# Two-layer hybrid network of gated recurrence, sparse attention, retention and memory cross-attention

A Trainium2 kernel in Tile, and a series of changes to it. Each change is traced through the code, then its result is given.

The kernel keeps the hidden state as eight `self.h` tiles and runs each layer's blocks mostly on tiles with features on the partitions. Most projections are matmuls on high and low parts (`acc_fm`) into one-bank PSUM tiles. ScalarE and VectorE then drain the results, and with GpSimd gate and normalise them, mostly in `[128, 512]` slots of tag `"a"`. In `first`, a generator `first_fill` holds part of the projections, the compressed-attention steps and the output gates; each `self.pump()` in `hgrn_mix` and `nsa_pairs` advances it to its next `yield`, so the code's write order follows the pump count. The framework derives the waits between conflicting accesses from the order in which the code accesses each tile.

## The inputs

The reference program's inputs, by name, type and shape:

~~~text
x: float32 [1, 512, 1024]
p: float32 [2, 1, 512, 256]
norm_g: float32 [2, 1024]
w_in: float32 [2, 1024, 4376]
hgrn_lb: float32 [2, 512]
hgrn_onorm_g: float32 [2, 128]
nsa_qnorm_g: float32 [2, 64]
nsa_knorm_g: float32 [2, 3, 64]
cmp_pe: float32 [2, 2, 32, 64]
cmp_w1: float32 [2, 2, 2048, 128]
cmp_w2: float32 [2, 2, 128, 64]
w_out: float32 [2, 1024, 1024]
ple_norm_g: float32 [2, 1024]
w_pg: float32 [2, 1024, 1024]
w_pp: float32 [2, 256, 1024]
mem_2: float32 [1, 256, 1024]
norm_mix_2: float32 [2, 1024]
w_in_2: float32 [2, 1024, 5888]
conv_w_2: float32 [2, 3, 256]
w_a_out_2: float32 [2, 256, 1024]
ret_gn_2: float32 [2, 512]
w_b_out_2: float32 [2, 512, 1024]
sg_ln_2: float32 [2, 256]
sg_w_2: float32 [2, 4, 128, 128]
sg_b_2: float32 [2, 4, 128]
w_c_out_2: float32 [2, 256, 1024]
w_o_2: float32 [2, 1024, 1024]
norm_xa_2: float32 [2, 1024]
norm_mem_2: float32 [2, 1024]
xa_q_2: float32 [2, 1024, 1024]
xa_k_2: float32 [2, 1024, 1024]
xa_v_2: float32 [2, 1024, 1024]
xa_o_2: float32 [2, 1024, 1024]
norm_ffn_2: float32 [2, 1024]
w1_2: float32 [2, 1024, 2816]
w3_2: float32 [2, 1024, 2816]
w2_2: float32 [2, 2816, 1024]
final_norm_2: float32 [1024]
~~~

## The kernel

This version passes the check below. Parts that the changes do not touch are left out, as marked.

~~~python
import numpy as np
from contextlib import ExitStack
import concourse.bass as bass
import concourse.tile as tile
from concourse import mybir
from concourse._compat import with_exitstack
FT = mybir.dt.float32
FR = mybir.dt.float32r
BF = mybir.dt.bfloat16
U8 = mybir.dt.uint8
AF = mybir.ActivationFunctionType
OP = mybir.AluOpType
AX = mybir.AxisListType.X
L = 2
T = 512
D = 1024
KT = 8
TT = 4
M = 256
EPS = 1e-6
FGROUPS = (8, 7, 7)
FOFF = (0, 8, 15)
HF, HI, HQ = 512, 1024, 0
HGO, HZ = 1536, 2048
NQ = 2560
KCM, VCM, KSL, VSL, KWN, VWN = 3072, 3200, 3328, 3456, 3584, 3712
NG, NZ = 3840, 3864
PAIR = np.concatenate([np.r_[j * 64:(j + 1) * 64, (j + 4) * 64:(j + 5) * 64] for j in range(4)])
GCOL = np.array([b * 8 + hd * 4 + j for j in range(4) for b in range(3) for hd in range(2)])
RDIM = np.concatenate([np.r_[0:16, 32:48], np.r_[16:32, 48:64]])
RPERM = np.concatenate([h * 64 + RDIM for h in range(4)])
# ... lines 32 to 68 left out
def fm(w):
    k, n = w.shape
    return w.reshape(k // 128, 128, n).transpose(1, 0, 2).reshape(128, -1)
def w_arrays(a):
    w1, w2 = a["w_in"], a["w_in_2"]
    def cols(l, c, n=128):
        return w1[l][:, c:c + n]
# ... lines 76 to 105 left out
        def c2(nm, n, perm=None):
            w = w2[l][:, W2_IN[nm]:W2_IN[nm] + n]
            return w if perm is None else w[:, perm]
# ... lines 109 to 138 left out
LEVELS = (64, 32, 16, 8, 4, 2, 1)
def consts():
# ... lines 141 to 167 left out
    c["ncos"], c["nsin"] = np.tile(cos, (2, 1)), np.tile(sin, (2, 1))
# ... lines 169 to 175 left out
    c["rcos"], c["rsin"] = np.tile(cos, (2, 1)), np.tile(sin, (2, 1))
# ... lines 177 to 185 left out
CORDER = ("ident", "causal", "cmask", "lm", "lt", "lmask", "blk2", "ncos", "nsin",
          "rcos", "rsin", "decay", "zeta", "xi", "cd", "tril")
CWIDTH = dict(ident=128, causal=128, cmask=256, lm=1024, lt=128, lmask=896, blk2=2,
              ncos=512, nsin=512, rcos=512, rsin=512, decay=512, zeta=4, xi=256, cd=2, tril=128)
COFF = {}
# ... lines 191 to 194 left out
CTOTAL = _o
PORDER = (("norm_g", 8), ("ple", 8), ("nmix", 8), ("nxa", 8), ("nmem", 8), ("nffn", 8), ("onorm", 1), ("qg", 1),
          ("kg", 3), ("pe", 64), ("cw2", 128), ("conv", 6), ("rgn", 4))
POFF = {}
# ... lines 199 to 203 left out
PTOTAL = _o + 8
def params(a):
    def colw(v):
        return v.reshape(-1, 128).T
    def two(v):
        return np.concatenate([v, v])[:, None]
    out = []
    for nm, _ in PORDER:
        for l in range(L):
# ... lines 213 to 222 left out
            elif nm == "pe":
                out.append(np.concatenate([np.tile(a["cmp_pe"][l, s].T, (2, 1)) for s in range(2)], axis=1))
# ... lines 225 to 232 left out
def tiles_t(x):
    return np.ascontiguousarray(x.T.reshape(-1, 128, x.shape[0]).transpose(1, 0, 2))
# ... lines 235 to 258 left out
class Norm:
    def __init__(self, k, n=T, wait=1):
        self.k, self.n, self.acc, self.done = k, n, k.nacc, 0
        if wait is not None:
            k.mid = [lambda: None] * wait + [lambda: self.to(1), lambda: self.to(2)]
    def to(self, step):
        if self.done < 1 <= step:
            self.rc_ = self.k.norm_cols(self.acc, self.n)
            self.done = 1
        if self.done < 2 <= step:
            self.rs_ = self.k.norm_rows(self.rc_, self.n)
            self.done = 2
    def get(self, i):
        self.to(i)
        return self.rs_ if i == 2 else self.rc_[:, :, 0]
    rs = property(lambda self: self.get(2))
    rc = property(lambda self: self.get(1))
class Kern:
    def __init__(self, ctx, tc, w, x, p, mem, prm, cst, sgw, rows, out):
        self.tc, self.nc = tc, tc.nc
        self.w, self.x, self.p, self.mem, self.prm_d, self.cst_d, self.sgw_d, self.rows_d, self.out = w, x, p, mem, prm, cst, sgw, rows, out
        pool = lambda name, **k: ctx.enter_context(tc.tile_pool(name=name, **k))
# ... lines 281 to 292 left out
    def slot(self, name="a", dt=FT):
        return self.ap.tile([128, 512], dt, name=name, tag="a", bufs=self.NSLOT)
    def yslot(self, name="y", dt=FR):
        return self.ap.tile([128, 512], dt, name=name, tag="a", bufs=self.NSLOT)
    def small(self, shape, name="sm", dt=FT, bufs=8):
        return self.sp.tile(shape, dt, name=name, tag=f"{name}", bufs=bufs)
    LIN, XB = 2, 6
    def lin_bank(self):
        return self.ps.tile([128, 512], FT, name="lin_" + self.lname, tag="lin", bufs=self.LIN)
    def tm_bank(self):
        if self.LIN >= 4:
            return self.lin_bank()
        return self.ps.tile([128, 512], FT, name="lin_" + self.lname, tag="xb", bufs=self.XB)
    def xbank(self, name="xb"):
        return self.ps.tile([128, 512], FT, name=name, tag="xb", bufs=self.XB)
    NSLOT = 44
    RAW, HLB = 4, 2
    def load_ahead(self, upto, parts=1):
        while self.dma_i < min(len(self.plan), upto):
            i = self.dma_i
            key, n = self.plan[i]
            t = self.wp.tile([128, 1024], FT, name="wraw", tag="wraw", bufs=self.RAW)
# ... lines 315 to 321 left out
    def load_to(self, upto):
        for _ in self.load_ahead(upto):
            pass
    def ahead(self):
        with self.tc.high_priority(offset=None if self.wi else 0):
            self._ahead()
    def _ahead(self):
        self.load_to(self.wi + self.RAW + 1)
        while self.split_i < min(self.dma_i, self.wi + self.HLB):
# ... lines 331 to 336 left out
            h = self.wp.tile([128, 1024], FR, name="whi", tag="whi", bufs=self.HLB)
            lo = self.wp.tile([128, 1024], FR, name="wlo", tag="wlo", bufs=self.HLB)
# ... lines 339 to 344 left out
    def chunk(self, key, shape):
        self.ahead()
        i = self.wi
        assert self.plan[i][0] == key, (self.plan[i], key)
        self.wi += 1
        self.lname = f"{key[0]}{key[1]}"
        n = self.plan[i][1]
        f = lambda t: t[:, :n].rearrange("p (k c) -> p k c", c=shape)
        if key[0] == "cw1":
            return f(self.raw.pop(i))
        h, lo = self.hl.pop(i)
        return f(h), f(lo)
    fill = iter(())
    def pump(self, n=1):
        for _ in range(n):
            next(self.fill, None)
    mid = []
    def tick(self):
        if self.mid:
            self.mid.pop(0)()
    def acc_fm(self, ps, wh, wl, xs, n=T, first=True, last=True):
        mm = self.nc.tensor.matmul
        for k, (xh, xl) in enumerate(xs):
            a, b = first and k == 0, last and k == len(xs) - 1
            mm(ps[:, :n], lhsT=wh[:, k, :], rhs=xh[:, :n], start=a, stop=False)
            mm(ps[:, :n], lhsT=wh[:, k, :], rhs=xl[:, :n], start=False, stop=False)
            mm(ps[:, :n], lhsT=wl[:, k, :], rhs=xh[:, :n], start=False, stop=b)
    def lin_steps(self, key, xs, n=T):
        wh, wl = self.chunk(key, 128)
        ps = self.lin_bank()
        h = len(xs) // 2
        self.acc_fm(ps, wh[:, :h], wl[:, :h], xs[:h], n, last=False)
        self.tick()
        yield
        self.acc_fm(ps, wh[:, h:], wl[:, h:], xs[h:], n, first=False)
        self.tick()
        return ps
    def lin_fm(self, key, xs, n=T):
        steps = self.lin_steps(key, xs, n)
        try:
            while True:
                next(steps)
        except StopIteration as e:
            return e.value
    def lin_tm(self, keys, ncol, xs, ntt=TT):
        mm = self.nc.tensor.matmul
        self.lname = keys[0][0] + str(keys[0][1])
# ... lines 392 to 405 left out
        return pss
    def split(self, src, name="y", scale=None):
        h, lo = self.yslot(name + "h"), self.yslot(name + "l")
        self.nc.scalar.activation(h, src, AF.Copy)
        self.nc.vector.tensor_tensor(lo, src, h.bitcast(FT), op=OP.subtract)
        return h, lo
    def norm_begin(self, g):
        self.ng, self.nacc, self.xs = g, None, []
    def norm_sq(self, k):
        self.sumsq(self.h[k], k == 0, 512, k >= 5)
    def norm_tile(self, k):
        nc = self.nc
        h, g = self.h[k], self.ng[:, k:k + 1]
        xh = self.ap.tile([128, 512], FR, name="xh", tag="xh", bufs=8)
        xl = self.ap.tile([128, 512], FR, name="xl", tag="xl", bufs=8)
        nc.scalar.activation(xh, h, AF.Copy, scale=g)
        nc.vector.scalar_tensor_tensor(xl, h, g, xh.bitcast(FT), op0=OP.mult, op1=OP.subtract)
        self.xs.append((xh, xl))
    def norm_full(self, k, N):
        t = self.slot("xn")
        self.nc.vector.scalar_tensor_tensor(t, self.h[k], self.ng[:, k:k + 1], N.rs, op0=OP.mult, op1=OP.mult)
        xh = self.ap.tile([128, 512], FR, name="xh", tag="xh", bufs=8)
        xl = self.ap.tile([128, 512], FR, name="xl", tag="xl", bufs=8)
        self.nc.scalar.activation(xh, t, AF.Copy)
        self.nc.vector.tensor_tensor(xl, t, xh.bitcast(FT), op=OP.subtract)
        return xh, xl
    def sumsq(self, h, first, n, late=False):
        nc = self.nc
        sq = self.slot("sq")
        nc.scalar.activation(sq[:, :n], h[:, :n], AF.Square)
        if first:
            self.nacc = sq
        else:
            acc = self.slot("nacc")
            eng = nc.vector if late else nc.gpsimd
            eng.tensor_tensor(acc[:, :n], self.nacc[:, :n], sq[:, :n], op=OP.add)
            self.nacc = acc
    def rsqrt(self, out, ps, scale):
        nc = self.nc
        nc.scalar.activation(out, ps, AF.Sqrt, scale=scale, bias=self.eps[:out.shape[0]])
        nc.vector.reciprocal(out, out)
    def norm_cols(self, acc, n):
        nt = n // 128
        ps = self.xbank("nps")
        for t in range(nt):
            self.nc.tensor.matmul(ps[:, 2 * t:2 * t + 2], lhsT=acc[:, t * 128:(t + 1) * 128], rhs=self.ones[:, :2],
                                  start=True, stop=True)
        rc = self.small([128, 4, 2], "rc", bufs=3)
        self.rsqrt(rc[:, :nt], ps[:, :2 * nt].rearrange("p (t u) -> p t u", u=2), 1.0 / D)
        return rc
    def norm_rows(self, rc, n):
        ps = self.spread([rc[:, t, 0:1] for t in range(n // 128)])
        rs = self.ap.tile([128, 512], FT, name="rs", tag="rs", bufs=2)
        self.nc.scalar.activation(rs[:, :n], ps[:, :n], AF.Copy)
        return rs
    def evac(self, ps, rs, name="e"):
        t = self.slot(name)
        self.nc.vector.tensor_tensor(t, ps, rs, op=OP.mult)
        return t
    def start(self):
        nc = self.nc
        self.h = []
        g0 = self.cp.tile([128, KT], FT, name="g0")
        self.prm = self.cp.tile([128, PTOTAL], FT, name="prm")
        ahead = self.load_ahead(4, 2)
        for k in range(KT):
            h = self.cp.tile([128, 512], FT, name=f"h{k}")
# ... lines 473 to 484 left out
        self.ones = self.cp.tile([128, 128], FT, name="ones")
        nc.vector.memset(self.ones, 1.0)
        self.eps = self.cp.tile([128, 1], FT, name="eps")
        nc.vector.memset(self.eps, EPS)
        self.c = {}
        def load(nm, dt=FT, eng=None):
            n = CWIDTH[nm]
            src = self.cst_d[:, COFF[nm]:COFF[nm] + n]
            if dt == FT:
                t = self.bp.tile([128, n], FT, name="c_" + nm)
                nc.sync.dma_start(t, src)
            else:
                t = self.bp.tile([128, n], dt, name="c_" + nm)
# ... lines 498 to 506 left out
        self.identb = self.cp.tile([128, 128], BF, name="identb")
        nc.vector.tensor_copy(self.identb, self.ident)
        self.qg = self.cp.tile([128, L], FT, name="qg8")
        nc.vector.tensor_scalar(self.qg, self.P("qg"), 0.125, None, op0=OP.mult)
        self.og = self.cp.tile([128, L], FT, name="og4")
        nc.vector.tensor_scalar(self.og, self.P("onorm"), 0.25, None, op0=OP.mult)
        self.rg = self.cp.tile([128, L * 4], FT, name="rg2")
        nc.vector.tensor_scalar(self.rg, self.P("rgn"), 0.5, None, op0=OP.mult)
    def P(self, nm, l=None):
        o, c = POFF[nm]
        if l is None:
            return self.prm[:, o:o + c * L]
        return self.prm[:, o + l * c:o + (l + 1) * c]
    def first_consts(self, pool):
        self.bp = pool
        for nm, dt in (("lm", FR), ("lt", FR), ("lmask", U8), ("causal", BF), ("cmask", BF)):
            self.load(nm, dt)
        for nm in ("blk2", "ncos", "nsin"):
            self.load(nm)
    def second_consts(self, pool):
        self.bp = pool
        for nm in ("rcos", "rsin", "decay", "zeta", "xi", "cd", "tril"):
            self.load(nm)
    def first(self, l):
        nc = self.nc
        N = Norm(self)
        xs = self.xs
        self.hgrn_in(l, xs, N)
        gate = []
        self.fill = self.first_fill(l, self.xs, gate)
        self.hgrn_mix(l)
        self.yn = []
        part = []
        def begin():
            wh, wl = self.chunk(("wout", l, 0), 128)
            ps = self.lin_bank()
            ys = [self.split(z, "y") for z in gate] + self.yn
            self.acc_fm(ps, wh[:, :7], wl[:, :7], ys, last=False)
            part.extend((ps, wh, wl, ys))
        self.nsa_pairs(l, begin)
        for _ in self.ple(l, self.px, 1):
            pass
        pp = self.pp
        ps0, wh, wl, ys = part
        ys = ys[:4] + self.yn
        self.norm_begin(self.P("ple", l))
        for m in range(8):
            if m == 0:
                ps = ps0
                self.acc_fm(ps, wh[:, 7:], wl[:, 7:], ys[7:], first=False)
            else:
                ps = self.lin_fm(("wout", l, m), ys)
            nc.vector.tensor_tensor(self.h[m], ps, self.h[m], op=OP.add)
            self.norm_tile(m)
            self.norm_sq(m)
        N = Norm(self)
        xs = self.xs
        self.norm_begin(self.P("norm_g", 1) if l == 0 else self.P("nmix", 0))
        def pg(m, ps):
            z = self.evac(ps, N.rs, "pg")
            nc.scalar.activation(z, z, AF.Tanh, scale=0.5)
            nc.vector.scalar_tensor_tensor(z, z, 1.0, pp[m], op0=OP.add, op1=OP.mult)
            nc.vector.tensor_tensor(self.h[m], self.h[m], z, op=OP.add)
            self.norm_sq(m)
        ps = [self.lin_fm(("wpg", l, m), xs) for m in range(2)]
        for m in range(8):
            pg(m, ps[m] if m < 2 else self.lin_fm(("wpg", l, m), xs))
        for m in range(8):
            self.norm_tile(m)
    def first_fill(self, l, xs, gate):
        nc = self.nc
        lin = self.lin_steps
        ks, sqs = [], []
        st = self.small([128, 6, 4, 2], "qkst", bufs=1)
        self.rq = st
        self.kh, self.kl = [self.ap.tile([128, 2, 512], FR, name=nm, tag=nm, bufs=1) for nm in ("kh", "kl")]
        def norm_in(i):
            ps = self.xbank("qst")
            self.stat_cols(ps, sqs[i], 0, self.c["blk2"])
            nc.vector.tensor_copy(st[:, i], ps[:, :8].rearrange("p (t h) -> p t h", h=2))
        def norm_all():
            f = st.rearrange("p i t h -> p (i t h)")
            self.rsqrt(f, f, 1.0 / 64)
        def norm_out(i):
            e = self.slot("half")
            nc.vector.tensor_copy(e.rearrange("p (t h d) -> p t h d", h=2, d=64),
                                  st[:, 4 + i, :, :, None].to_broadcast([128, 4, 2, 64]))
            ps = self.spread([e[:, t * 128:(t + 1) * 128] for t in range(TT)])
            k = ks[i]
            nc.vector.tensor_tensor(k, k, ps, op=OP.mult)
            nc.scalar.activation(self.kh[:, i], k, AF.Copy)
            nc.vector.tensor_tensor(self.kl[:, i], k, self.kh[:, i].bitcast(FT), op=OP.subtract)
        def gate_in(nm, i):
            ps = yield from lin((nm, l, i), xs)
            t = self.slot("th")
            nc.scalar.activation(t, ps, AF.Tanh, scale=0.5)
            if nm == "hgo":
                es.append(t)
                return
            nc.vector.scalar_tensor_tensor(t, t, 1.0, ps, op0=OP.add, op1=OP.mult)
            if nm == "nz":
                self.nzg.append(t)
            else:
                nc.vector.scalar_tensor_tensor(t, es[i], 1.0, t, op0=OP.add, op1=OP.mult)
                gate.append(t)
        self.q0, self.q1, self.nzg, self.pp = [], [], [], []
        es, px, rs = [], [], []
        def rotated(i):
            if i < 4:
                self.q1.append(self.split(rs[i], "q1"))
            else:
                ks.append(rs[i])
        for i in range(6):
            ps = yield from lin(("nq", l, i) if i < 4 else (("ksl", "kwn")[i - 4], l), xs)
            sq = self.slot("qsq")
            nc.scalar.activation(sq, ps, AF.Square)
            sqs.append(sq)
            q = self.slot("q")
            g = self.qg[:, l:l + 1] if i < 4 else self.P("kg", l)[:, i - 3:i - 2]
            nc.scalar.activation(q, ps, AF.Copy, scale=g)
            rs.append(self.rope(q))
            if i < 4:
                self.q0.append(q)
            if i:
                norm_in(i - 1)
                rotated(i - 1)
            yield
        small = [lambda: (norm_in(5), rotated(5)), norm_all]
        small += [lambda i=i: norm_out(i) for i in range(2)]
        def cmp(t):
            if t < TT:
                self.nsa_cmp(t, 0)
            if t:
                self.nsa_cmp(t - 1, 1)
        small += [lambda t=t: cmp(t) for t in range(TT + 1)]
        big = [(nm, i) for nm in ("nz", "hgo", "hz") for i in range(4)]
        for nm, i in big:
            if (nm, i) == ("hz", 0):
                for k in range(2):
                    s = self.slot("pin")
                    nc.gpsimd.dma_start(s, self.p[l, :, k, :])
                    px.append(s)
            for _ in gate_in(nm, i):
                if small:
                    small.pop(0)()
                yield
            if small:
                small.pop(0)()
            yield
        r = self.stat_inv(self.ost, 16, 1.0 / 128, "oi")
        px = [self.split(s, "p") for s in px]
        for m in self.ple(l, px, 0):
            for c in range(2):
                self.hgrn_out(l, gate, r, m - 1 + c)
            yield
        self.px = px
    def ple(self, l, px, i):
        wh, wl = self.chunk(("wpp", l, i), 128)
        for m in range(4):
            ps = self.lin_bank()
            self.acc_fm(ps, wh[:, m * 2:m * 2 + 2], wl[:, m * 2:m * 2 + 2], px)
            t = self.slot("pp")
            self.nc.scalar.activation(t, ps, AF.Copy, scale=0.5)
            self.pp.append(t)
            if m % 2:
                yield m
    def hgrn_in(self, l, xs, N):
# ... lines 674 to 677 left out
        self.kt = []
        for t in range(TT):
            fl = self.slot("fl")
            nc.scalar.activation(fl, pf[t], AF.Copy, scale=N.rc[:, t:t + 1])
            self.kt.append(fl)
        cm = [self.evac(self.lin_fm((nm, l), xs), N.rs, "cm") for nm in ("kcm", "vcm")]
        steps = [self.compress(l, s, cm[s]) for s in range(2)]
        for x in steps:
# ... lines 686 to 688 left out
        self.V = []
        for t in range(TT):
            v = self.slot("V")
            nc.scalar.activation(v, pv[t], AF.Copy, scale=N.rc[:, t:t + 1])
            self.V.append(v)
        pv = self.lin_tm([("vtm", l, i) for i in range(3)], 280, xs)
        self.gth = self.small([128, 4, 24], "gth", bufs=1)
        self.vt = []
        for t in range(TT):
            if t % 2 == 0:
                v = self.slot("vt")
# ... lines 700 to 712 left out
    def forget(self, l):
        nc = self.nc
        fls, ln1 = self.kt, []
        if l:
            omlb, lb = self.lb
        for t in range(TT):
            e = self.slot("ee")
            nc.scalar.activation(e, fls[t], AF.Abs)
            last = nc.scalar.activation(e, e, AF.Exp, scale=-1.0)
            ln1.append(e)
        with self.tc.issue_after(last.ins):
            for t in range(TT):
                last = nc.scalar.activation(ln1[t], ln1[t], AF.Ln, bias=1.0)
        self.lf = []
        for t in range(TT):
            lsig, fl = ln1[t], fls[t]
            nc.vector.scalar_tensor_tensor(lsig, fl, 0.0, lsig, op0=OP.min, op1=OP.subtract)
            nc.vector.tensor_tensor(fl, lsig, fl, op=OP.subtract)
            with self.tc.issue_after(last.ins):
                e = nc.scalar.activation(fl, fl, AF.Exp)
                if l:
                    e = nc.scalar.activation(lsig, lsig, AF.Exp)
            if l:
                nc.vector.tensor_tensor(fl, fl, omlb, op=OP.mult)
                nc.vector.tensor_tensor(lsig, lsig, omlb, op=OP.mult)
                nc.vector.scalar_tensor_tensor(lsig, lsig, 1e-18, lb, op0=OP.max, op1=OP.add)
            self.lf.append(lsig)
        if l:
# ... lines 741 to 759 left out
    def hgrn_mix(self, l):
# ... lines 761 to 768 left out
        def chunk_split(c):
            lfs[c] = self.split(self.lf[c], "lf")
        def chunk_in(c):
            lh, ll = lfs.pop(c)
            kt = self.kt[c]
            kq = self.ap.tile([128, 2, 4, 128], FT, name="kq", tag="kq", bufs=2)
# ... lines 775 to 822 left out
        def chunk_out(c, S):
            lh, ll, kq, kd, ebl, A, qb = cs.pop(c)
            V = self.V[c]
            po = self.xbank("po")
            for h in range(4):
                s = slice(h * 128, (h + 1) * 128)
                mm(po[:, s], lhsT=V[:, s], rhs=A[:, s], start=True, stop=c == 0)
                if c:
                    mm(po[:, s], lhsT=S[:, s], rhs=qb[:, s], start=False, stop=True)
            O = self.slot("O")
            nc.scalar.activation(O, po, AF.Copy)
            self.O.append(O)
            sq = self.slot("osq")
            nc.scalar.activation(sq, O, AF.Square)
            if c == 3:
                return sq, None
            pd = self.xbank("pd")
            for h in range(4):
                s = slice(h * 128, (h + 1) * 128)
                mm(pd[:, s], lhsT=kd[:, s], rhs=V[:, s], start=True, stop=True)
            Sn = self.slot("S")
            if not c:
                nc.vector.tensor_copy(Sn, pd)
            else:
                for h in range(4):
                    s = slice(h * 128, (h + 1) * 128)
                    nc.vector.scalar_tensor_tensor(Sn[:, s], S[:, s], ebl[:, h:h + 1], pd[:, s], op0=OP.mult, op1=OP.add)
            return sq, Sn
        def chunk_stat(c, sq):
            ps = self.xbank("ost")
            self.stat_cols(ps, sq, 0, self.ones[:, :1])
            nc.vector.tensor_copy(self.ost[:, c * 4:c * 4 + 4], ps[:, :4])
        units = [(c, h) for c in range(4) for h in range(4)]
        chunk_split(0)
        chunk_in(0)
        E = {0: levels(0, 0)}
        S = None
        for i, (c, h) in enumerate(units):
            if h == 0 and c < 3:
                chunk_split(c + 1)
            if h == 2 and c < 3:
                chunk_in(c + 1)
            if i < 15:
                E[i + 1] = levels(*units[i + 1])
            if h == 0 and c:
                sq, S = chunk_out(c - 1, S)
            if h == 1 and c:
                chunk_stat(c - 1, sq)
            scores(c, h, E.pop(i))
            self.pump(self.HPUMP[i])
        sq, S = chunk_out(3, S)
        self.pump()
        chunk_stat(3, sq)
    DEEP = 2
    HPUMP = (1,) * 16
    def stat_cols(self, ps, sq, o, rhs):
        n = rhs.shape[1]
        for t in range(TT):
            self.nc.tensor.matmul(ps[:, (o + t) * n:(o + t + 1) * n], lhsT=sq[:, t * 128:(t + 1) * 128], rhs=rhs,
                                  start=True, stop=True)
    def stat_inv(self, ps, n, scale, name):
        r = self.small([128, 16], name, bufs=2)
        self.rsqrt(r[:, :n], ps[:, :n], scale)
        return r
    def spread(self, cols):
        ps = self.xbank("spr")
        for t, c in enumerate(cols):
            c = c if c.shape[1] == 128 else c.to_broadcast([128, 128])
            self.nc.tensor.transpose(ps[:, t * 128:(t + 1) * 128], c, self.ident)
        return ps
    def hgrn_out(self, l, gate, r, c):
        nc = self.nc
        ps = self.spread([r[:, c * 4 + h:c * 4 + h + 1] for h in range(4)])
        nc.vector.scalar_tensor_tensor(self.O[c], self.O[c], self.og[:, l:l + 1], ps, op0=OP.mult, op1=OP.mult)
        for h in range(4):
            s = slice(c * 128, (c + 1) * 128)
            nc.gpsimd.tensor_tensor(gate[h][:, s], gate[h][:, s], self.O[c][:, h * 128:(h + 1) * 128], op=OP.mult)
    ROT = [(i + 8) % 16 if i < 16 else i for i in range(32)]
    ROT2 = [(i + 16) % 32 for i in range(32)]
    def rope(self, q, tab="n", rot=None):
        nc = self.nc
        sh = self.slot("sh")
        nc.vector.stream_shuffle(sh, q, rot or self.ROT)
        o = self.slot("rp")
        nc.gpsimd.tensor_tensor(o, q, self.c[tab + "cos"], op=OP.mult)
        nc.gpsimd.tensor_tensor(sh, sh, self.c[tab + "sin"], op=OP.mult)
        nc.gpsimd.tensor_tensor(o, o, sh, op=OP.add)
        return o
    def compress(self, l, s, cm):
# ... lines 912 to 915 left out
        for x in range(2):
            t = self.slot("kk")
            t3 = t.rearrange("p (k b i) -> p k b i", k=2, i=8)
            if x:
                nc.gpsimd.memset(t3[:, :, 31, :], 0.0)
            for kv in range(2):
                src = cm[kv * 64:kv * 64 + 64].rearrange("p (b i u) -> p b i u", i=8, u=2)
                for par in range(2):
                    pr = slice(par * 64, par * 64 + 64)
                    b = pe[kv * 64:kv * 64 + 64, x * 16:x * 16 + 16].rearrange("p (i u) -> p i u", u=2)[:, None, :, par]
                    nc.vector.tensor_tensor(t3[pr, kv, :32 - x], src[:, x:, :, par], b.to_broadcast([64, 32 - x, 8]), op=OP.add)
            kk.append(t)
        yield
        ps = self.xbank("pc")
        for x in range(2):
            w = self.chunk(("cw1", l, s * 2 + x), 128)
            for i in range(8):
                lhs = kk[x].rearrange("p (c i) -> p c i", i=8)[:, :, i]
                mm(ps[:, :64], lhsT=w[:, i, :], rhs=lhs, start=x == 0 and i == 0, stop=x == 1 and i == 7)
        hT, th = self.small([128, 2, 64], "hid", bufs=2), self.small([128, 64], "hth", bufs=2)
        with self.tc.high_priority(offset=300):
            nc.scalar.activation(th, ps[:, :64], AF.Tanh, scale=0.5)
            nc.vector.scalar_tensor_tensor(hT[:, 0], th, 1.0, ps[:, :64], op0=OP.add, op1=OP.mult)
            nc.vector.tensor_copy(hT[:, 1], hT[:, 0])
        yield
        p2 = self.xbank("pc2")
        mm(p2[:, :64], lhsT=hT.rearrange("p a c -> p (a c)"), rhs=self.P("cw2", l)[:, s * 64:(s + 1) * 64], start=True, stop=True)
        if s:
            self.vc = self.small([128, 128], "vc", bufs=2)
            nc.gpsimd.memset(self.vc, 0.0)
            for i in range(4):
                r = slice(i * 32, i * 32 + 32)
                nc.scalar.activation(self.vc[r, (i % 2) * 64:(i % 2) * 64 + 64], p2[r, :64], AF.Copy, scale=0.5)
            return
        kc = self.small([64, 2, 64], "kc", bufs=1)
        sq = self.small([64, 64], "kcsq", bufs=1)
        r = self.small([64, 2], "kcr", bufs=1)
        with self.tc.high_priority(offset=300):
            nc.scalar.activation(kc[:, 0], p2[:64, :64], AF.Copy, scale=0.5)
# ... lines 955 to 961 left out
        nc.tensor.transpose(p3[:, :64], kc.rearrange("p a d -> p (a d)"), self.ident[:64, :64])
        self.kc = self.small([128, 64], "kcT", bufs=2)
        nc.gpsimd.memset(self.kc, 0.0)
        for kv in range(2):
            r, c = slice(kv * 64, kv * 64 + 64), slice(kv * 32, kv * 32 + 32)
            nc.vector.tensor_scalar(self.kc[r, c], p3[r, c], self.P("kg", l)[r, 0:1], None, op0=OP.mult)
    def nsa_cmp(self, t, step):
        nc = self.nc
        mm = nc.tensor.matmul
        ts = slice(t * 128, (t + 1) * 128)
        if step:
            P = self.Pc.pop(0)
            pt = self.xbank("ptc")
            for jj in range(2):
                nc.tensor.transpose(pt[:, jj * 128:jj * 128 + 128], P[:, jj * 128:jj * 128 + 128], self.ident)
            for jj in range(2):
                nc.vector.tensor_copy(self.pc[jj][:, ts], pt[:, jj * 128:jj * 128 + 128])
            return
        if t == 0:
            self.pc = [self.slot("pcT") for _ in range(2)]
            self.Pc = []
        S = self.xbank("Sc")
        for j in range(4):
            s = slice(j * 64, j * 64 + 64)
            mm(S[:, s], lhsT=self.q0[j][:, ts], rhs=self.kc, start=True, stop=False)
            mm(S[:, s], lhsT=self.identb, rhs=self.c["cmask"][:, t * 64:t * 64 + 64], start=False, stop=True)
        nm, sm = self.small([128, 8], "cnm", bufs=2), self.small([128, 8], "csm", bufs=2)
        P = self.slot("Pc")
        self.Pc.append(P)
        P3 = P[:, :256].rearrange("p (h c) -> p h c", c=32)
        f = lambda t: t[:, :256].rearrange("p (j h c) -> p j h c", h=2, c=32)
        nc.vector.tensor_tensor(f(P), f(S), self.rq[:, :4, t, :, None].to_broadcast([128, 4, 2, 32]), op=OP.mult)
        nc.vector.tensor_reduce(nm, P3, axis=AX, op=OP.max)
        nc.vector.tensor_scalar(nm, nm, -1e20, None, op0=OP.max)
        nc.vector.tensor_tensor(P3, P3, nm[:, :, None].to_broadcast([128, 8, 32]), op=OP.subtract)
        nc.scalar.activation(P[:, :256], P[:, :256], AF.Exp)
        nc.vector.tensor_reduce(sm, P3, axis=AX, op=OP.add)
        nc.vector.tensor_scalar(sm, sm, 1e-30, 4.0, op0=OP.max, op1=OP.mult)
        nc.vector.reciprocal(sm, sm)
        g = self.gth[:, t, :].rearrange("p (j b h) -> p j b h", b=3, h=2)[:, :, 0, :]
        s3 = sm.rearrange("p (j h) -> p j h", h=2)
        nc.vector.scalar_tensor_tensor(s3, g, 1.0, s3, op0=OP.add, op1=OP.mult)
        nc.vector.tensor_tensor(P3, P3, sm[:, :, None].to_broadcast([128, 8, 32]), op=OP.mult)
    def nsa_pairs(self, l, begin):
# ... lines 1006 to 1008 left out
        def probs(j, t, bs):
            ts = slice(t * 128, (t + 1) * 128)
            n = 128 * (t + 1)
            nb = len(bs)
            nm, sm = self.small([128, 2, 2], "nm", bufs=4), self.small([128, 2, 2], "sm", bufs=4)
            Ss = [self.xbank("S") for _ in range(2)]
            qh, ql = self.q1[j]
            bb = slice(bs[0], bs[-1] + 1)
            for i, (q, k) in enumerate(((qh, self.kh), (ql, self.kh), (qh, self.kl))):
                for hd in range(2):
# ... lines 1019 to 1030 left out
            for hd in range(2):
                P = self.slot("P")
                for i, b in enumerate(bs):
                    c = slice(i * n, i * n + n)
                    nc.scalar.activation(P[:, c], Ss[hd][:, c], AF.Exp, scale=rq[:, hd:hd + 1], bias=nm[:, i, hd:hd + 1],
# ... lines 1036 to 1039 left out
            nc.vector.reciprocal(s, s)
            o = j * 6 + 2 + bs[0] * 2
            g = self.gth[:, t, o:o + nb * 2].rearrange("p (b h) -> p b h", h=2)
            nc.vector.scalar_tensor_tensor(s, g, 1.0, s, op0=OP.add, op1=OP.mult)
            for i, b in enumerate(bs):
                nc.vector.tensor_scalar(Ps[b, 0], Ps[b, 0], sm[:, i, 0:1], None, op0=OP.mult)
                nc.scalar.activation(Ps[b, 1], Ps[b, 1], AF.Copy, scale=sm[:, i, 1:2])
            return Ps
        def values(j, t, bs, Ps):
            ts = slice(t * 128, (t + 1) * 128)
            n = 128 * (t + 1)
            if t == 0:
                po[0] = self.xbank("no")
            PTs = []
            for hd in range(2):
                pt = self.xbank("pt")
                for k, b in enumerate(bs):
                    for i in range(t + 1):
                        s = slice(i * 128, (i + 1) * 128)
                        nc.tensor.transpose(pt[:, k * n + i * 128:k * n + (i + 1) * 128], Ps[b, hd][:, s], self.ident)
                PT = self.slot("PT")
                m = len(bs) * n
                if hd:
                    nc.scalar.activation(PT[:, :m], pt[:, :m], AF.Copy)
                else:
                    nc.vector.tensor_copy(PT[:, :m], pt[:, :m])
                PTs.append(PT)
            last = bs[-1] == 1 and t == TT - 1
            for k, b in enumerate(bs):
                for i in range(t + 1):
                    for hd in range(2):
                        v = self.vt[i][:, b * 128 + hd * 64:b * 128 + hd * 64 + 64]
                        mm(po[0][hd * 64:hd * 64 + 64, ts], lhsT=v, rhs=PTs[hd][:, k * n + i * 128:k * n + (i + 1) * 128],
                           start=t == 0 and b == 0, stop=False)
            if last:
                r = slice((j % 2) * 64, (j % 2) * 64 + 64)
                mm(po[0], lhsT=self.vc[r, :], rhs=self.pc[j // 2][r, :], start=False, stop=True)
                O = self.slot("on")
                nc.vector.tensor_tensor(O, po[0], self.nzg[j], op=OP.mult)
                self.yn.append(self.split(O, "y"))
        branches = [((0, 1),), ((0, 1),), ((0,), (1,)), ((0,), (1,))]
        units = [(j, t, bs) for j in range(4) for t in range(TT) for bs in branches[t]]
        n = len(units)
        Ps = {}
        for i in range(n + self.DEEP):
            if i < n:
                Ps[i] = probs(*units[i])
            if i == n:
                self.pump(99)
                begin()
            if i >= self.DEEP:
                values(*units[i - self.DEEP], Ps.pop(i - self.DEEP))
                if i < n - 1:
                    self.pump()
    def second(self, l):
        nc = self.nc
        N = Norm(self)
        xs = self.xs
        pv = self.lin_tm([("rv", l, i) for i in range(4)], 512, xs)
        rv = []
        for t in range(TT):
            v = self.slot("rv")
            nc.scalar.activation(v, pv[t], AF.Copy, scale=N.rc[:, t:t + 1])
            rv.append(v)
        pv = self.lin_tm([("sv", l, i) for i in range(2)], 256, xs)
        sv = []
        for t in range(TT):
            if t % 2 == 0:
                v2 = self.slot("sv")
# ... lines 1109 to 1111 left out
        self.sg_norm(l, sv)
        q = [self.rope(self.evac(self.lin_fm(("rq", l, i), xs), N.rs, "rq"), "r", self.ROT2) for i in range(2)]
        k = [self.rope(self.evac(self.lin_fm(("rk", l, i), xs), N.rs, "rk"), "r", self.ROT2) for i in range(2)]
        ya, yc, yb, gs = [], [], [], []
        cv = {}
        def cin(nm, i):
            cv[nm, i] = self.evac(self.lin_fm((nm, l, i), xs), N.rs, nm)
            if nm == "ab":
                ya.append(self.conv(l, i, cv))
        def gin(i):
            g = self.evac(self.lin_fm(("g", l, i), xs), N.rs, "g")
            th = self.slot("thg")
            nc.scalar.activation(th, g, AF.Tanh, scale=0.5)
            nc.vector.scalar_tensor_tensor(g, th, 1.0, g, op0=OP.add, op1=OP.mult)
            gs.append(g)
        todo = [lambda nm=nm, i=i: cin(nm, i) for i in range(2) for nm in ("ax", "ac", "ab")]
        todo += [lambda i=i: yc.append(self.sgate(l, i, xs, N, sv)) for i in range(2)]
        todo += [lambda i=i: gin(i) for i in range(4)]
        self.fill = (f() for f in todo)
        self.retention(l, q, k, rv)
        self.pump(99)
        for i in range(4):
            nc.vector.tensor_tensor(gs[i], gs[i], self.rr[i], op=OP.mult)
            yb.append(self.split(gs[i], "yb"))
        memp = self.mem_prep(l)
        next(memp)
        ms = []
        for m in range(8):
# ... lines 1140 to 1142 left out
            for nm in ("ga", "gb", "gc"):
                g = self.evac(self.lin_fm((nm, l, m), xs), N.rs, nm)
                nc.scalar.activation(g, g, AF.Tanh, scale=0.5)
                gs.append(g)
            wh, wl = self.chunk(("wy", l, m), 128)
            o = 0
            for i, y in enumerate((ya, yb, yc)):
                ps = self.lin_bank()
                self.acc_fm(ps, wh[:, o:o + len(y)], wl[:, o:o + len(y)], y)
                o += len(y)
                nc.vector.scalar_tensor_tensor(gs[i], gs[i], 1.0, ps, op0=OP.add, op1=OP.mult)
            nc.gpsimd.tensor_tensor(gs[0], gs[0], gs[1], op=OP.add)
            nc.gpsimd.tensor_tensor(gs[0], gs[0], gs[2], op=OP.add)
            ms.append(self.split(gs[0], "mg"))
        xk, xv = self.mem_in(l, *mem)
        self.norm_begin(self.P("nxa", l))
        for m in range(8):
            ps = self.lin_fm(("wo", l, m), ms)
            nc.vector.scalar_tensor_tensor(self.h[m], ps, 0.5, self.h[m], op0=OP.mult, op1=OP.add)
            self.norm_tile(m)
            self.norm_sq(m)
        part = {}
        def begin(m, o):
            wh, wl = self.chunk(("xo", l, m), 128)
            ps = self.lin_bank()
            self.acc_fm(ps, wh[:, :6], wl[:, :6], o[:6], last=False)
            part[m] = (ps, wh, wl)
# ... lines 1170 to 1180 left out
        N = Norm(self)
# ... lines 1182 to 1246 left out
    def retention(self, l, q, k, v):
# ... lines 1248 to 1258 left out
        def state(j):
# ... lines 1260 to 1267 left out
            R = self.slot("R")
# ... lines 1269 to 1291 left out
        def values(h, sc):
            j, g = divmod(h, 2)
            gs = slice(g * 64, g * 64 + 64)
            po = self.xbank("ro")
            for n in range(4):
                s = slice(n * 128, (n + 1) * 128)
                mm(po[:, s], lhsT=v[n][:, h * 128:(h + 1) * 128], rhs=sc[:, s], start=True, stop=n == 0)
                if n:
                    mm(po[:, s], lhsT=Rs[j][gs, (n - 1) * 128:n * 128], rhs=qxs[j][gs, s], start=False, stop=True)
            o = self.slot("ro")
            nc.scalar.activation(o, po, AF.Copy)
            return o
        def centre(h, o):
            pm = self.xbank("rmu")
            mm(pm, lhsT=self.ones, rhs=o, start=True, stop=True)
            nc.vector.scalar_tensor_tensor(o, pm, -1.0 / 128, o, op0=OP.mult, op1=OP.add)
            sq = self.slot("rsq")
            nc.scalar.activation(sq, o, AF.Square)
            rd.append(o)
            return sq
# ... lines 1312 to 1332 left out
    def mem_prep(self, l):
# ... lines 1334 to 1336 left out
        def load(k):
            t = self.slot("mem")
            nc.gpsimd.dma_start(t.rearrange("p (k m) -> p k m", k=2), self.mem[:, 2 * k:2 * k + 2, :])
            ts.append(t)
# ... lines 1341 to 1364 left out
        N = Norm(self, M, None)
# ... lines 1366 to 1395 left out
    def cross(self, l, xk, xv, emit_out):
        nc = self.nc
        mm = nc.tensor.matmul
        N = Norm(self)
        xs = self.xs
        out, qs, PTs = [], {}, {}
        def q_in(i, ps=None):
            ps = ps or self.lin_fm(("xq", l, i), xs)
            q = self.slot("xq")
            nc.vector.scalar_tensor_tensor(q, ps, 1.0 / 16, N.rs, op0=OP.mult, op1=OP.mult)
            qs[i] = self.split(q, "xq")
        def probs(h, tp):
            S = self.xbank("xS")
# ... lines 1409 to 1419 left out
            P = self.slot("xP")
# ... lines 1421 to 1441 left out
        def values(h, d):
            PT = PTs[h]
            ps = self.xbank("xo")
            c = h * 256 + d * 128
            for i in range(2):
                vh, vl = [v[:, c % 512:c % 512 + 128] for v in xv[i][c // 512]]
                ph, pl = PT[i]
                mm(ps, lhsT=vh, rhs=ph, start=i == 0, stop=False)
                mm(ps, lhsT=vh, rhs=pl, start=False, stop=False)
                mm(ps, lhsT=vl, rhs=ph, start=False, stop=i == 1)
            oh, ol = self.yslot("xoh"), self.yslot("xol")
            nc.scalar.activation(oh, ps, AF.Copy)
            nc.vector.tensor_tensor(ol, ps, oh.bitcast(FT), op=OP.subtract)
            out.append((oh, ol))
# ... lines 1456 to 1458 left out
        P = {}
# ... lines 1460 to 1478 left out
    def finish(self):
        nc = self.nc
        rc = self.norm_cols(self.nacc, T)
        rs = self.spread([rc[:, t, 0:1] for t in range(TT)])
        o, _ = POFF["final"]
        for m in range(8):
            y = self.slot("y")
            nc.vector.scalar_tensor_tensor(y, self.h[m], self.prm[:, o + m:o + m + 1], rs, op0=OP.mult, op1=OP.mult)
            nc.sync.dma_start(self.out[m], y)
@with_exitstack
def tile_kernel(ctx: ExitStack, tc: tile.TileContext, w, x, p, mem, prm, cst, sgw, rows, out):
    k = Kern(ctx, tc, w, x, p, mem, prm, cst, sgw, rows, out)
    k.start()
    with tc.tile_pool(name="c1", bufs=1) as pool:
# ... lines 1493 to 1495 left out
    with tc.tile_pool(name="c2", bufs=1) as pool:
# ... lines 1497 to 1500 left out
_INS = ["in_w", "in_x", "in_p", "in_mem", "in_prm", "in_cst", "in_sgw", "in_rows"]
def kernel(**inputs):
# ... lines 1503 to 1506 left out
    args = [nc.dram_tensor(n, arrays[n].shape, mybir.dt.from_np(arrays[n].dtype), kind="ExternalInput").ap() for n in _INS]
    args.append(nc.dram_tensor("out_0", (KT, 128, T), FT, kind="ExternalOutput").ap())
# ... lines 1509 to 1514 left out
~~~

## The check

Each version is built for the chip and then run in the instruction-level simulator with its race detector on. The run must end, and the outputs must be finite and agree with the reference within bounds. A version can fail by a data race (a PSUM bank conflict among them), a semaphore race, a deadlock, NaN or inf, wrong values, a read of memory that it has not written, or a refusal by the build. The simulator fills memory that was never written with NaN and refuses most reads of bytes that still belong to an earlier tile. Tile gives a tile its slot at its first write; tiles of one tag take their slots in the order in which the code first writes them, while other ready work may be reordered; a deadlock over slots is found when the kernel is built.

## Change 1, to the kernel above

~~~diff
--- before.py
+++ after.py
@@ -633,12 +633,7 @@
             yield
         small = [lambda: (norm_in(5), rotated(5)), norm_all]
         small += [lambda i=i: norm_out(i) for i in range(2)]
-        def cmp(t):
-            if t < TT:
-                self.nsa_cmp(t, 0)
-            if t:
-                self.nsa_cmp(t - 1, 1)
-        small += [lambda t=t: cmp(t) for t in range(TT + 1)]
+        small += [lambda t=t, s=s: self.nsa_cmp(t, s) for t in range(TT) for s in range(2)]
         big = [(nm, i) for nm in ("nz", "hgo", "hz") for i in range(4)]
         for nm, i in big:
             if (nm, i) == ("hz", 0):
@@ -970,7 +965,7 @@
         mm = nc.tensor.matmul
         ts = slice(t * 128, (t + 1) * 128)
         if step:
-            P = self.Pc.pop(0)
+            P = self.Pc
             pt = self.xbank("ptc")
             for jj in range(2):
                 nc.tensor.transpose(pt[:, jj * 128:jj * 128 + 128], P[:, jj * 128:jj * 128 + 128], self.ident)
@@ -979,15 +974,13 @@
             return
         if t == 0:
             self.pc = [self.slot("pcT") for _ in range(2)]
-            self.Pc = []
         S = self.xbank("Sc")
         for j in range(4):
             s = slice(j * 64, j * 64 + 64)
             mm(S[:, s], lhsT=self.q0[j][:, ts], rhs=self.kc, start=True, stop=False)
             mm(S[:, s], lhsT=self.identb, rhs=self.c["cmask"][:, t * 64:t * 64 + 64], start=False, stop=True)
         nm, sm = self.small([128, 8], "cnm", bufs=2), self.small([128, 8], "csm", bufs=2)
-        P = self.slot("Pc")
-        self.Pc.append(P)
+        P = self.Pc = self.slot("Pc")
         P3 = P[:, :256].rearrange("p (h c) -> p h c", c=32)
         f = lambda t: t[:, :256].rearrange("p (j h c) -> p j h c", h=2, c=32)
         nc.vector.tensor_tensor(f(P), f(S), self.rq[:, :4, t, :, None].to_broadcast([128, 4, 2, 32]), op=OP.mult)
~~~

The change queues both steps of `nsa_cmp` for each `t` as separate consecutive entries of `small`, and makes `self.Pc` one tile reference instead of a list. Two things are to be checked: whether all four column blocks of `self.pc` are written before `values` first reads them as `rhs`, and whether `self.Pc` at each step 1 is the tile that step 0 wrote for the same `t`.

`small` now has 12 entries: four for the norms, then eight `nsa_cmp` steps. The six `nq`, `ksl` and `kwn` passes yield twice each, so resumes 1 to 12 of the fill pop nothing; from resume 13 on, each pops one entry. `hgrn_mix` makes 17 resumes. In `nsa_pairs`, unit 5 is `j` = 0, `t` = 3, `bs` = (1,), and with `DEEP = 2` its `values` runs at `i` = 7. Pumps at `i` = 2 to 6 add five, giving 22 resumes and ten popped entries: the four norms and both steps for `t` = 0, 1, 2.

Both steps for `t` = 3 are still queued. Unit 5 is `last`, and its matmul reads all 512 columns of `self.pc[0]` through `rhs=self.pc[j // 2][r, :]`. Columns 384 to 511 have not been written and still hold the bytes of the slot's earlier tile. The write comes later in the code, so it can only be ordered after this read. A chip would multiply stale data.

Step 1 directly follows step 0 of the same `t`, so `self.Pc` is the right tile each time.

Verdict: it reads memory that it has not written, or goes out of bounds.

Result: the version read memory that it had not written, or went out of bounds.

~~~text
RuntimeError: Attempt to read data for sbuf tensor pcT_2186 (id: 327) accessed memory that's potentially conflicting with
  - lfl_1608 (line 296, id: 271)
~~~

## Change 2, to the kernel above

~~~diff
--- before.py
+++ after.py
@@ -540,7 +540,8 @@
         def begin():
             wh, wl = self.chunk(("wout", l, 0), 128)
             ps = self.lin_bank()
-            ys = [self.split(z, "y") for z in gate] + self.yn
+            self.gy.append(self.split(gate[3], "y"))
+            ys = self.gy + self.yn
             self.acc_fm(ps, wh[:, :7], wl[:, :7], ys, last=False)
             part.extend((ps, wh, wl, ys))
         self.nsa_pairs(l, begin)
@@ -601,16 +602,24 @@
             t = self.slot("th")
             nc.scalar.activation(t, ps, AF.Tanh, scale=0.5)
             if nm == "hgo":
+                nc.gpsimd.tensor_scalar(t, t, 1.0, None, op0=OP.add)
                 es.append(t)
                 return
             nc.vector.scalar_tensor_tensor(t, t, 1.0, ps, op0=OP.add, op1=OP.mult)
             if nm == "nz":
                 self.nzg.append(t)
-            else:
-                nc.vector.scalar_tensor_tensor(t, es[i], 1.0, t, op0=OP.add, op1=OP.mult)
-                gate.append(t)
+                return
+            nc.gpsimd.tensor_tensor(t, t, es[i], op=OP.mult)
+            for c in range(4):
+                s = slice(c * 128, (c + 1) * 128)
+                nc.gpsimd.tensor_tensor(t[:, s], t[:, s], self.O[c][:, i * 128:(i + 1) * 128], op=OP.mult)
+            gate.append(t)
+            if i == 1:
+                px.extend(self.split(s, "p") for s in pin)
+            if i:
+                self.gy.append(self.split(gate[i - 1], "y"))
         self.q0, self.q1, self.nzg, self.pp = [], [], [], []
-        es, px, rs = [], [], []
+        es, px, pin, rs = [], [], [], []
         def rotated(i):
             if i < 4:
                 self.q1.append(self.split(rs[i], "q1"))
@@ -639,13 +648,15 @@
             if t:
                 self.nsa_cmp(t - 1, 1)
         small += [lambda t=t: cmp(t) for t in range(TT + 1)]
+        small += [lambda c=c: self.hgrn_out(l, c) for c in range(4)]
+        self.gy = []
         big = [(nm, i) for nm in ("nz", "hgo", "hz") for i in range(4)]
         for nm, i in big:
             if (nm, i) == ("hz", 0):
                 for k in range(2):
                     s = self.slot("pin")
                     nc.gpsimd.dma_start(s, self.p[l, :, k, :])
-                    px.append(s)
+                    pin.append(s)
             for _ in gate_in(nm, i):
                 if small:
                     small.pop(0)()
@@ -653,11 +664,7 @@
             if small:
                 small.pop(0)()
             yield
-        r = self.stat_inv(self.ost, 16, 1.0 / 128, "oi")
-        px = [self.split(s, "p") for s in px]
         for m in self.ple(l, px, 0):
-            for c in range(2):
-                self.hgrn_out(l, gate, r, m - 1 + c)
             yield
         self.px = px
     def ple(self, l, px, i):
@@ -873,7 +880,7 @@
         sq, S = chunk_out(3, S)
         self.pump()
         chunk_stat(3, sq)
-    DEEP = 2
+    DEEP = 3
     HPUMP = (1,) * 16
     def stat_cols(self, ps, sq, o, rhs):
         n = rhs.shape[1]
@@ -890,13 +897,13 @@
             c = c if c.shape[1] == 128 else c.to_broadcast([128, 128])
             self.nc.tensor.transpose(ps[:, t * 128:(t + 1) * 128], c, self.ident)
         return ps
-    def hgrn_out(self, l, gate, r, c):
-        nc = self.nc
-        ps = self.spread([r[:, c * 4 + h:c * 4 + h + 1] for h in range(4)])
-        nc.vector.scalar_tensor_tensor(self.O[c], self.O[c], self.og[:, l:l + 1], ps, op0=OP.mult, op1=OP.mult)
-        for h in range(4):
-            s = slice(c * 128, (c + 1) * 128)
-            nc.gpsimd.tensor_tensor(gate[h][:, s], gate[h][:, s], self.O[c][:, h * 128:(h + 1) * 128], op=OP.mult)
+    def hgrn_out(self, l, c):
+        if c == 0:
+            assert len(self.O) == 4
+            self.or_ = self.stat_inv(self.ost, 16, 1.0 / 128, "oi")
+        ps = self.spread([self.or_[:, c * 4 + h:c * 4 + h + 1] for h in range(4)])
+        O = self.O[c]
+        self.nc.vector.scalar_tensor_tensor(O, O, self.og[:, l:l + 1], ps, op0=OP.mult, op1=OP.mult)
     ROT = [(i + 8) % 16 if i < 16 else i for i in range(32)]
     ROT2 = [(i + 16) % 32 for i in range(32)]
     def rope(self, q, tab="n", rot=None):
@@ -1048,7 +1055,7 @@
         def values(j, t, bs, Ps):
             ts = slice(t * 128, (t + 1) * 128)
             n = 128 * (t + 1)
-            if t == 0:
+            if t == TT - 1 and bs[0] == 0:
                 po[0] = self.xbank("no")
             PTs = []
             for hd in range(2):
@@ -1064,13 +1071,13 @@
                 else:
                     nc.vector.tensor_copy(PT[:, :m], pt[:, :m])
                 PTs.append(PT)
-            last = bs[-1] == 1 and t == TT - 1
+            last = t == 0
             for k, b in enumerate(bs):
                 for i in range(t + 1):
                     for hd in range(2):
                         v = self.vt[i][:, b * 128 + hd * 64:b * 128 + hd * 64 + 64]
                         mm(po[0][hd * 64:hd * 64 + 64, ts], lhsT=v, rhs=PTs[hd][:, k * n + i * 128:k * n + (i + 1) * 128],
-                           start=t == 0 and b == 0, stop=False)
+                           start=t == TT - 1 and b == 0 and i == 0, stop=False)
             if last:
                 r = slice((j % 2) * 64, (j % 2) * 64 + 64)
                 mm(po[0], lhsT=self.vc[r, :], rhs=self.pc[j // 2][r, :], start=False, stop=True)
@@ -1078,7 +1085,7 @@
                 nc.vector.tensor_tensor(O, po[0], self.nzg[j], op=OP.mult)
                 self.yn.append(self.split(O, "y"))
         branches = [((0, 1),), ((0, 1),), ((0,), (1,)), ((0,), (1,))]
-        units = [(j, t, bs) for j in range(4) for t in range(TT) for bs in branches[t]]
+        units = [(j, t, bs) for j in range(4) for t in reversed(range(TT)) for bs in branches[t]]
         n = len(units)
         Ps = {}
         for i in range(n + self.DEEP):
~~~

The change moves `hgrn_out` ahead of the `hz` gates, splits gates and `pin` earlier, reverses `t` in `nsa_pairs`, and sets `DEEP` to 3. Two things are to be checked: whether the one `start` per `hd` half of `po[0]` leaves every column block accumulating only its own products, and whether `hgrn_out` has scaled all four `self.O` tiles before the `hz` gates read them.

Each `j` now begins at `t` = 3, and `start` is true only there, for `b` = 0 and `i` = 0, once per `hd`. The Trainium skill's page "PSUM — Partial Sum Buffer" says such a matmul clears the written-bits of the bank over the quadrants it writes, here the 64 partitions of that half. Columns 384 to 511 then accumulate their later products. Each block for `t` = 2, 1, 0 finds clear bits, overwrites once and adds afterwards. The `last` matmul, at `t` = 0, finds every bit set and adds. It first runs at `i` = 8, after 17 + 5 = 22 resumes of the fill; `cmp(4)` ran at resume 21.

`small` has 13 entries, popped at resumes 13 to 25. `hgrn_out` takes 22 to 25, after `hgrn_mix` has appended four `self.O` tiles and filled `self.ost`. `hz` 0 is ninth in `big`, and its multiplies run at resume 30, so all four tiles are scaled before being read.

The `hgo` add puts tanh + 1 in `es`, and `hz` multiplies by it plainly. At `begin`, four `gy` and three `yn` pairs match `wh[:, :7]`.

Verdict: it passes the check.

Result: the version passed the check.

## Change 3, to the kernel above

~~~diff
--- before.py
+++ after.py
@@ -970,7 +970,7 @@
         mm = nc.tensor.matmul
         ts = slice(t * 128, (t + 1) * 128)
         if step:
-            P = self.Pc.pop(0)
+            P = self.Pc
             pt = self.xbank("ptc")
             for jj in range(2):
                 nc.tensor.transpose(pt[:, jj * 128:jj * 128 + 128], P[:, jj * 128:jj * 128 + 128], self.ident)
@@ -979,15 +979,13 @@
             return
         if t == 0:
             self.pc = [self.slot("pcT") for _ in range(2)]
-            self.Pc = []
         S = self.xbank("Sc")
         for j in range(4):
             s = slice(j * 64, j * 64 + 64)
             mm(S[:, s], lhsT=self.q0[j][:, ts], rhs=self.kc, start=True, stop=False)
             mm(S[:, s], lhsT=self.identb, rhs=self.c["cmask"][:, t * 64:t * 64 + 64], start=False, stop=True)
         nm, sm = self.small([128, 8], "cnm", bufs=2), self.small([128, 8], "csm", bufs=2)
-        P = self.slot("Pc")
-        self.Pc.append(P)
+        P = self.Pc = self.slot("Pc")
         P3 = P[:, :256].rearrange("p (h c) -> p h c", c=32)
         f = lambda t: t[:, :256].rearrange("p (j h c) -> p j h c", h=2, c=32)
         nc.vector.tensor_tensor(f(P), f(S), self.rq[:, :4, t, :, None].to_broadcast([128, 4, 2, 32]), op=OP.mult)
~~~

The change replaces the `self.Pc` list with a reference to the latest `Pc` tile, leaving the call order in `cmp` as it was. Two things are to be checked: whether step 1 of `nsa_cmp` for `t - 1` transposes the tile that step 0 wrote for `t - 1`, and whether all column blocks of `self.pc` are written before `values` reads them.

`cmp(t)` calls `self.nsa_cmp(t, 0)` first and `self.nsa_cmp(t - 1, 1)` second. Step 0 now rebinds `self.Pc` to its new tile, and step 1 reads whatever `self.Pc` names. In `cmp(1)`, step 0 binds the tile for `t` = 1, then step 1 for `t` = 0 transposes that tile into columns 0 to 127 of both `self.pc` tiles. `cmp(2)` puts the probabilities of `t` = 2 into block 1, and `cmp(3)` those of `t` = 3 into block 2. `cmp(4)` runs no step 0, so block 3 gets `t` = 3, the only correct block. The tile for `t` = 0 is never transposed.

`small` keeps nine entries, popped at resumes 13 to 21 of the fill. `values` first reads `self.pc` at `i` = 7, after 17 + 5 = 22 resumes, so all four column blocks hold written data.

The `last` matmul multiplies `self.vc` by these blocks, so the first 384 query positions get the compressed attention of positions 128 later. The result is finite and wrong.

Verdict: it gives wrong values.

Result: the version gave wrong values.

~~~text
output 0 (1, 512, 1024): relative error 9.638e-01 (under 2e-2 is asked for); farthest at (0, 212, 458): -4.9415435791015625 for 10.118067741394043
~~~
